# A change to a kernel

A Trainium2 kernel in Tile. Each change is traced through the code before it is run; then its result is given, and at the end why.

## The inputs

From the reference program:

~~~python
D_MODEL = 1024
BATCH = 1
SEQ = 512
DEPTH = 1
HEAD_DIM = 64
FOX_HEADS = 4
FOX_W = FOX_HEADS * HEAD_DIM
CONV_W = 256
CONV_K = 3
MLSTM_HEADS = 4
MLSTM_W = MLSTM_HEADS * HEAD_DIM
MLSTM_CHUNK = 64
SWA_Q_HEADS = 8
SWA_KV_HEADS = 2
SWA_W = SWA_Q_HEADS * HEAD_DIM
SWA_KV_W = SWA_KV_HEADS * HEAD_DIM
WINDOW = 128
Q_BLOCK = 128
REL_BUCKETS = 32
REL_MAX_DIST = 128
N_BRANCH = 4
D_FF = -(-8 * D_MODEL // (3 * 256)) * 256
EPS = 1e-6
SPLIT_SIZES = (FOX_W, FOX_W, FOX_W, FOX_HEADS,
               CONV_W, CONV_W, CONV_W,
               MLSTM_W, MLSTM_W, MLSTM_W, MLSTM_HEADS, MLSTM_HEADS, MLSTM_W,
               SWA_W, SWA_KV_W, SWA_KV_W,
               N_BRANCH * D_MODEL)
IN_COLS = sum(SPLIT_SIZES)
kernel_name = 'hybrid_fox_conv_mlstm_swa_block'
_drawn_inputs = setup_inputs
def setup_inputs(seed: int = 0) -> dict:
    key = jax.random.key(seed)
    ks = jax.random.split(key, 24)
    def nrm(k, shape, scale):
        return jax.random.normal(k, shape, jnp.float32) * scale
    return {
        'x': nrm(ks[0], (BATCH, SEQ, D_MODEL), 1.0),
        'rel_bias': nrm(ks[1], (REL_BUCKETS, SWA_Q_HEADS), 0.5),
        'attn_norm': 1.0 + nrm(ks[2], (DEPTH, D_MODEL), 0.05),
        'w_in': nrm(ks[3], (DEPTH, D_MODEL, IN_COLS), D_MODEL ** -0.5),
        'fox_f_bias': 3.0 + nrm(ks[4], (DEPTH, FOX_HEADS), 1.0),
        'fox_q_gain': 1.0 + nrm(ks[5], (DEPTH, HEAD_DIM), 0.05),
        'fox_k_gain': 1.0 + nrm(ks[6], (DEPTH, HEAD_DIM), 0.05),
        'conv_w': nrm(ks[7], (DEPTH, CONV_K, CONV_W), CONV_K ** -0.5),
        'mlstm_i_bias': nrm(ks[8], (DEPTH, MLSTM_HEADS), 0.1),
        'mlstm_f_bias': 4.0 + nrm(ks[9], (DEPTH, MLSTM_HEADS), 1.0),
        'mlstm_h_gain': 1.0 + nrm(ks[10], (DEPTH, MLSTM_W), 0.05),
        'swa_q_gain': 1.0 + nrm(ks[11], (DEPTH, HEAD_DIM), 0.05),
        'swa_k_gain': 1.0 + nrm(ks[12], (DEPTH, HEAD_DIM), 0.05),
        'swa_sinks': nrm(ks[13], (DEPTH, SWA_Q_HEADS), 1.0),
        'w_fox_out': nrm(ks[14], (DEPTH, FOX_W, D_MODEL), FOX_W ** -0.5),
        'w_conv_out': nrm(ks[15], (DEPTH, CONV_W, D_MODEL), CONV_W ** -0.5),
        'w_mlstm_out': nrm(ks[16], (DEPTH, MLSTM_W, D_MODEL), MLSTM_W ** -0.5),
        'w_swa_out': nrm(ks[17], (DEPTH, SWA_W, D_MODEL), SWA_W ** -0.5),
        'w_merge_out': nrm(ks[18], (DEPTH, D_MODEL, D_MODEL), D_MODEL ** -0.5),
        'ffn_norm': 1.0 + nrm(ks[19], (DEPTH, D_MODEL), 0.05),
        'w_gate': nrm(ks[20], (DEPTH, D_MODEL, D_FF), D_MODEL ** -0.5),
        'w_up': nrm(ks[21], (DEPTH, D_MODEL, D_FF), D_MODEL ** -0.5),
        'w_down': nrm(ks[22], (DEPTH, D_FF, D_MODEL), D_FF ** -0.5),
    }
def setup_inputs(seed=0):
    import zlib
    import numpy as np
    out = dict(_drawn_inputs(seed))
    spreads = {}
    factors = {'fox_q_gain': 7.141,
     'fox_k_gain': 7.031,
     'mlstm_i_bias': 64.0,
     'mlstm_h_gain': 4.112,
     'swa_q_gain': 8.0,
     'swa_k_gain': 8.0,
     'swa_sinks': 200.0,
     'rel_bias': 3.178}
    for name, (base, spread) in spreads.items():
        noise = np.random.default_rng([zlib.crc32(name.encode()), seed]).standard_normal(out[name].shape)
        drawn = base * np.exp(spread * noise) if base else spread * noise
        out[name] = __import__('jax').numpy.asarray(drawn.astype(out[name].dtype))
    for name, factor in factors.items():
        out[name] = (out[name] * factor).astype(out[name].dtype)
    return out
~~~

## The kernel

This version passes the check below. Parts that the changes do not touch are left out, as marked.

~~~python
from contextlib import ExitStack
import concourse.bass as bass
import concourse.tile as tile
from concourse import mybir
from concourse.masks import make_identity
from concourse._compat import with_exitstack
F32 = mybir.dt.float32
F32R = mybir.dt.float32r
BF16 = mybir.dt.bfloat16
AF = mybir.ActivationFunctionType
ALU = mybir.AluOpType
PSUM = bass.MemoryType.PSUM
DRAM = bass.MemoryType.DRAM
P = 128
D = 1024
NT = 512
NB = NT // P
KO = D // P
HD = 64
DFF = 2816
FB = DFF // P
EPS = 1e-6
NEG = -1.0e30
BIG = 3.0e38
LW = 384
FOX_H, ML_H, SWA_H, SWA_KV = 4, 4, 8, 2
NV = 396
C_AN, C_FN, C_FQ, C_FK, C_SQ, C_SK, C_HG, C_CW, C_GB = 0, 8, 16, 17, 18, 19, 20, 22, 28
N_COL = 29
TUNE = {
    "n_s": 58, "n_wk": 11, "w_raw": 4, "w_buf": 4, "w_ahead": 4, "mm": 4,
    "norm_lag": 18, "fox_p": 6, "fox_t": 4, "fox_v": 6, "swa_p": 10, "swa_t": 3, "swa_v": 5, "swa_d": 0,
    "ml_p": 4, "ml_v": 3, "ml_n": 8, "warm": 7, "xn_0": 3, "xn_p": 3,
}
@with_exitstack
def kernel_body(
    ctx: ExitStack,
    tc: tile.TileContext,
    xT: bass.AP,
    cols: bass.AP,
    sinks: bass.AP,
    rel_bias: bass.AP,
    onehot: bass.AP,
    w_tok: bass.AP,
    w_str: bass.AP,
    outT: bass.AP,
):
    nc = tc.nc
    const = ctx.enter_context(tc.tile_pool(name="const", bufs=1))
    big = ctx.enter_context(tc.tile_pool(name="big", bufs=1))
    psum = ctx.enter_context(tc.tile_pool(name="psum", bufs=1, space=PSUM))
    dram = ctx.enter_context(tc.tile_pool(name="dram", bufs=1, space=DRAM))
    N_S, N_WK = TUNE["n_s"], TUNE["n_wk"]
    W_RAW, W_BUF, W_AHEAD = TUNE["w_raw"], TUNE["w_buf"], TUNE["w_ahead"]
    def s_tile(name, dt=F32):
        return big.tile([P, NT], dt, tag="s", name=name, bufs=N_S)
    def wk(name, dt=F32):
        return big.tile([P, NT], dt, tag="wk", name=name, bufs=N_WK)
    def ps_mm(name):
        return psum.tile([P, NT], F32, tag="mm", name=name, bufs=TUNE["mm"])
    def ps_at(name):
        return psum.tile([P, NT], F32, tag="at", name=name, bufs=8 - TUNE["mm"])
    def small(name, n):
        return big.tile([P, n], F32, tag=f"sm{n}", name=name, bufs=4)
    nc.scalar.preload_act_table_set("natural_log_exp_and_others")
    col = const.tile([P, N_COL], F32, name="col")
    xc, wr = [], []
    for ko in range(KO):
        xc.append(wk(f"xc{ko}"))
        nc.sync.dma_start(xc[ko], xT[ko * P:(ko + 1) * P, :])
        if ko % 2 == 0:
            wr.append(big.tile([P, 2 * NV], F32, tag="wraw", name=f"wnr{ko}", bufs=W_RAW))
# ... lines 73 to 78 left out
    ident = const.tile([P, P], F32, name="ident")
    make_identity(nc, ident)
    ident_bf = const.tile([P, P], BF16, name="ident_bf")
    nc.gpsimd.tensor_copy(ident_bf, ident)
    ones = const.tile([P, 2], F32, name="ones")
    nc.gpsimd.memset(ones, 1.0)
    ones_r = const.tile([P, P], F32R, name="ones_r")
    nc.gpsimd.memset(ones_r.bitcast(F32), 1.0)
    blk = const.tile([P, P], F32R, name="blk")
# ... lines 88 to 90 left out
    mask_f = const.tile([P, P], F32, name="mask_f")
# ... lines 92 to 96 left out
    mask_bf = const.tile([P, P], BF16, name="mask_bf")
    nc.gpsimd.tensor_copy(mask_bf, mask_f)
    qgain = const.tile([P, 2], F32, name="qgain")
    nc.gpsimd.tensor_scalar(qgain[:, 0:1], col[:, C_FQ:C_FQ + 1], HD ** -0.5, None, op0=ALU.mult)
    nc.gpsimd.tensor_scalar(qgain[:, 1:2], col[:, C_SQ:C_SQ + 1], HD ** -0.5, None, op0=ALU.mult)
    def nc_table(name):
        tc.keep_in_program_order(nc.scalar.preload_act_table_set(name))
    def mm3(out, a, b, start, stop):
        nc.tensor.matmul(out, a[0], b[0], start=start, stop=False)
        nc.tensor.matmul(out, a[0], b[1], start=False, stop=False)
        nc.tensor.matmul(out, a[1], b[0], start=False, stop=stop)
    def split(hi, lo, src):
        nc.scalar.copy(hi, src)
        nc.vector.tensor_tensor(lo, src, hi.bitcast(F32), op=ALU.subtract)
    def scaled_split(hi, lo, src, scale):
        nc.scalar.activation(hi, src, AF.Copy, scale=scale)
        nc.vector.scalar_tensor_tensor(
            lo, src, scale, hi.bitcast(F32), op0=ALU.mult, op1=ALU.subtract)
    def rsqrt(v, out, y0, t):
        nc.scalar.activation(t, v, AF.Ln)
        nc.scalar.activation(y0, t, AF.Exp, scale=-0.5)
        nc.scalar.activation(t, y0, AF.Square)
        nc.vector.scalar_tensor_tensor(t, t, -0.5, v, op0=ALU.mult, op1=ALU.mult)
        nc.vector.scalar_tensor_tensor(out, t, 1.5, y0, op0=ALU.add, op1=ALU.mult)
    n_w = w_str.shape[0]
    stream = {"raw": 0, "split": 0, "raws": [], "ready": []}
    def w_load():
        i = stream["raw"]
        if i < n_w:
            stream["raw"] = i + 1
            raw = big.tile([P, 2 * NT], F32, tag="wraw", name=f"wr{i}", bufs=W_RAW)
            nc.sync.dma_start(raw, w_str[i])
            stream["raws"].append(raw)
    def w_split():
        i = stream["split"]
        if i >= n_w:
            return
        stream["split"] = i + 1
        while stream["raw"] <= min(i + W_RAW - 1, n_w - 1):
            w_load()
        hi = big.tile([P, 2 * NT], F32R, tag="whi", name=f"wh{i}", bufs=W_BUF)
        lo = big.tile([P, 2 * NT], F32R, tag="wlo", name=f"wl{i}", bufs=W_BUF)
        split(hi, lo, stream["raws"][i])
        for h in (slice(0, NT), slice(NT, 2 * NT)):
            stream["ready"].append((hi[:, h], lo[:, h]))
    def w_take():
        while len(stream["ready"]) <= W_AHEAD and stream["split"] < n_w:
            w_split()
        return stream["ready"].pop(0)
    def w_blk(w, j, n=P):
        return w[0][:, j * n:(j + 1) * n], w[1][:, j * n:(j + 1) * n]
    background, deferred = [], []
    pace = {"period": 4, "count": 0}
    def later(steps, fn):
        deferred.append([steps, fn])
    def bg():
        while background:
            try:
                next(background[0])
                return
            except StopIteration:
                background.pop(0)
    def tick():
        for d in deferred:
            d[0] -= 1
        due = [d for d in deferred if d[0] <= 0]
        for d in due:
            deferred.remove(d)
            d[1]()
        pace["count"] += 1
        if pace["count"] >= pace["period"] and not deferred:
            pace["count"] = 0
            bg()
    def flush(keep=0):
        while deferred:
            deferred.pop(0)[1]()
        while len(background) > keep:
            bg()
    warm = const.tile([P, NT], BF16, name="warm")
    nc.vector.memset(warm, 0.0)
    pw = ps_mm("warm_ps")
    for _ in range(TUNE["warm"]):
        nc.tensor.matmul(pw, warm[:, 0:P], warm, start=True, stop=True)
    xg = []
    ssq = wk("ssq")
    ps_n = [ps_at(f"psn{t}") for t in range(NB)]
    for ko in range(KO):
        g = col[:, C_AN + ko:C_AN + ko + 1]
        xh, xl = s_tile(f"xh{ko}", F32R), s_tile(f"xl{ko}", F32R)
        scaled_split(xh, xl, xc[ko], g)
        xg.append((xh, xl))
        half = slice((ko % 2) * NV, (ko % 2) * NV + NV)
        if ko % 2 == 0:
            wnh = big.tile([P, 2 * NV], F32R, tag="whi", name=f"wnh{ko}", bufs=W_BUF)
            wnl = big.tile([P, 2 * NV], F32R, tag="wlo", name=f"wnl{ko}", bufs=W_BUF)
            if ko:
                split(wnh, wnl, wr[ko // 2])
        if ko < 2:
            split(wnh[:, half], wnl[:, half], wr[0][:, half])
        wh, wl = wnh[:, half], wnl[:, half]
        for t in range(NB):
            tb = slice(t * P, (t + 1) * P)
            mm3(ps_n[t][:, 0:NV], (xh[:, tb], xl[:, tb]), (wh, wl), ko == 0, ko == KO - 1)
        if ko == 0:
            nc.scalar.activation(ssq, xc[ko], AF.Square)
        else:
            sq = wk(f"xsq{ko}")
            nc.scalar.activation(sq, xc[ko], AF.Square)
            nc.gpsimd.tensor_tensor(ssq, ssq, sq, op=ALU.add)
    rb_ = s_tile("r_b")
    epsv = s_tile("epsv")
    rcol = const.tile([P, NB], F32, name="rcol")
    def norm_rows(ssq, r_out, epsv_out, tag):
        pv = ps_mm(f"pv_{tag}")
        h, l = wk(f"sh_{tag}", F32R), wk(f"sl_{tag}", F32R)
        nc.vector.tensor_copy(h, ssq)
        nc.vector.tensor_tensor(l, ssq, h.bitcast(F32), op=ALU.subtract)
        nc.tensor.matmul(pv, ones_r, h, start=True, stop=False)
        nc.tensor.matmul(pv, ones_r, l, start=False, stop=True)
        v = wk(f"v_{tag}")
        nc.vector.tensor_scalar(v, pv, 1.0 / D, EPS, op0=ALU.mult, op1=ALU.add)
        if epsv_out is not None:
            nc.vector.tensor_scalar(epsv_out, v, EPS, None, op0=ALU.mult)
        rsqrt(v, r_out, wk(f"y0_{tag}"), wk(f"t_{tag}"))
    pc = ps_mm("pc")
    pcv = pc[:, 0:2 * NB].rearrange("p (t c) -> p t c", c=2)
    for t in range(NB):
        nc.tensor.matmul(pcv[:, t, :], ssq[:, t * P:(t + 1) * P], ones[:, 0:2], start=True, stop=True)
    vc, yc, tcl = small("vc", 4), small("yc", 4), small("tcl", 4)
    nc.vector.tensor_scalar(vc, pcv[:, :, 0], 1.0 / D, EPS, op0=ALU.mult, op1=ALU.add)
    rsqrt(vc, rcol, yc, tcl)
    norm_rows(ssq, rb_, epsv, "a")
    snk = const.tile([P, SWA_H], F32, name="snk")
    nc.sync.dma_start(snk, bass.AP(sinks.tensor, sinks.offset, [[0, P], [1, SWA_H]]))
    rb = const.tile([33, SWA_H], F32, name="rb")
    nc.gpsimd.memset(rb, NEG)
    nc.sync.dma_start(rb[0:32, :], rel_bias)
    oh = const.tile([33, LW], F32, name="oh")
    nc.sync.dma_start(oh, onehot)
    nsnk = const.tile([P, SWA_H], F32, name="nsnk")
    nc.gpsimd.tensor_scalar(nsnk, snk, -1.0, None, op0=ALU.mult)
    vf = [s_tile(f"vf{t}", F32R) for t in range(NB)]
    vs2 = [s_tile(f"vs{i}", F32R) for i in range(2)]
    vs = [vs2[t // 2][:, (t % 2) * 256:(t % 2) * 256 + 256] for t in range(NB)]
    gc = wk("gc")
    nc.gpsimd.memset(gc[:, 0:NB * 96], 0.0)
    gcv = gc[:, 0:NB * 96].rearrange("p (t g) -> p t g", g=96)
    for t in range(NB):
        r1 = rcol[:, t:t + 1]
        for v, c0, n in ((vf[t], 0, FOX_H), (vs[t], 256, SWA_KV)):
            vv = v.rearrange("p (h u d) -> p h u d", h=n, u=2)
            src = ps_n[t][:, c0:c0 + n * HD].rearrange("p (h d) -> p h d", h=n)
            scaled_split(vv[:, :, 0, :], vv[:, :, 1, :], src, r1)
        gdst = gcv[:, t, :].rearrange("p (a b) -> p a b", b=32)[:, :, 0:4]
        nc.vector.tensor_scalar(
            gdst, ps_n[t][:, 384:396].rearrange("p (a b) -> p a b", b=4), r1, None, op0=ALU.mult)
    d_rows = dram.tile([12, NT], F32, name="d_rows")
    acol = const.tile([P, NB, 4], F32, name="acol")
    negc, negm, gexp = [], [], []
    def bcast_row(name, row, part=P):
        t = s_tile(name)
        nc.scalar.dma_start(t, bass.AP(d_rows.tensor, d_rows.offset + row * NT, [[0, P], [1, NT]]))
        return t
    def gate_rows():
        yield
        pg = ps_at("pg")
# ... lines 263 to 273 left out
        on = wk("g_on")
# ... lines 275 to 284 left out
        nc.vector.tensor_copy(ai[32:36], u[64:68])
        nc.vector.tensor_tensor(ai[32:36], ai[32:36], c[32:36], op=ALU.subtract)
        m = wk("g_m")
        nc.vector.tensor_tensor_scan(m[32:36], on[32:36], ai[32:36], 0.0, op0=ALU.mult, op1=ALU.max)
        nc.vector.tensor_tensor(u[32:36], c[32:36], m[32:36], op=ALU.add)
        nc.scalar.activation(u[32:36], u[32:36], AF.Exp, scale=-1.0)
        nc.scalar.dma_start(d_rows[8:12], u[32:36])
        nc.vector.tensor_scalar(m[32:36], m[32:36], -1.0, None, op0=ALU.mult)
        nc.scalar.dma_start(d_rows[4:8], m[32:36])
        yield
        pa = ps_at("pa")
        for t in range(NB):
            nc.tensor.transpose(pa[:, t * 64:(t + 1) * 64], ai[0:64, t * P:(t + 1) * P], ident[0:64, 0:64])
        nc.vector.tensor_copy(acol, pa[:, 0:256].rearrange("p (t c) -> p t c", c=64)[:, :, 32:36])
        yield
    def ml_rows():
        for hh in range(ML_H):
            negm.append(bcast_row(f"negm{hh}", 4 + hh))
        for p in range(2):
            t = s_tile(f"gexp{p}")
            for j in range(2):
                nc.scalar.dma_start(
                    t[j * HD:(j + 1) * HD],
                    bass.AP(d_rows.tensor, d_rows.offset + (8 + 2 * p + j) * NT, [[0, HD], [1, NT]]))
            gexp.append(t)
    d_line = dram.tile([P, SWA_H, LW], F32, name="d_line")
    biasw = []
    def swa_bias_line():
        pl = ps_at("pl")
        nc.tensor.matmul(pl[0:SWA_H, 0:LW], rb, oh, start=True, stop=True)
        ln = wk("ln")
        nc.vector.tensor_copy(ln[0:SWA_H, 0:LW], pl[0:SWA_H, 0:LW])
        src = ln[0:SWA_H, 0:LW]
        src = bass.AP(src.tensor, src.offset, [src.ap[0], [0, P], [1, LW]])
        nc.scalar.dma_start(d_line.rearrange("p h w -> h p w"), src)
        yield
    def swa_bias_load():
        for i in range(4):
            t = s_tile(f"bw{i}")
            nc.scalar.dma_start(
                t.rearrange("p (h k) -> p h k", h=2),
                bass.AP(d_line.tensor, d_line.offset + 127 + 2 * i * LW,
                        [[SWA_H * LW - 1, P], [LW, 2], [1, 256]]))
            biasw.append(t)
    xn = []
    def normed_input(ko):
        t = wk(f"xs{ko}")
        nc.sync.dma_start(t, xT[ko * P:(ko + 1) * P, :])
        nc.gpsimd.tensor_tensor(t, t, rb_, op=ALU.mult)
        h, l = s_tile(f"xnh{ko}", F32R), s_tile(f"xnl{ko}", F32R)
        scaled_split(h, l, t, col[:, C_AN + ko:C_AN + ko + 1])
        xn.append((h, l))
    def proj(name, moving=None):
        ps = ps_mm(name)
        mv = moving or xn
        for ko in range(KO):
            if ko % 4 == 0:
                w = w_take()
            mm3(ps, w_blk(w, ko % 4), mv[ko], ko == 0, ko == KO - 1)
            tick()
        return ps
    def q_stack(name, src, scale=1.0):
        out = []
        for j in range(2):
            own, oth = slice(j * HD, j * HD + HD), slice(HD - j * HD, P - j * HD)
            t = s_tile(f"{name}q{j}", F32R)
            if scale == 1.0:
                split(t[own], t[oth], src[own])
            else:
                scaled_split(t[own], t[oth], src[own], scale)
            out.append(t)
        return out
    def k_stack(name, src):
        out = []
        for j in range(2):
            own, oth = slice(j * HD, j * HD + HD), slice(HD - j * HD, P - j * HD)
            a, b = s_tile(f"{name}a{j}", F32R), s_tile(f"{name}b{j}", F32R)
            nc.scalar.copy(a[own], src[own])
            nc.vector.tensor_copy(a[oth], a.bitcast(F32)[own])
            nc.vector.tensor_tensor(b[own], src[own], a.bitcast(F32)[own], op=ALU.subtract)
            nc.vector.tensor_copy(b[oth], b.bitcast(F32)[own])
            out.append((a, b))
        return out
    def head_normed(name, ps, gain, eps, then):
        qg, sq = s_tile(f"{name}g"), s_tile(f"{name}s")
        nc.scalar.activation(sq, ps, AF.Square)
        nc.scalar.activation(qg, ps, AF.Copy, scale=gain)
        s2 = sum_split(name, sq)
        later(TUNE["norm_lag"], lambda: head_normed_rest(name, qg, sq, s2, eps, then))
    def sum_split(name, sq):
        h, l = s_tile(f"{name}u", F32R), s_tile(f"{name}w", F32R)
        nc.vector.tensor_copy(h, sq)
        nc.gpsimd.tensor_tensor(l, sq, h.bitcast(F32), op=ALU.subtract)
        return h, l
    def head_sums(pm, s2):
        nc.tensor.matmul(pm, blk, s2[0], start=True, stop=False)
        nc.tensor.matmul(pm, blk, s2[1], start=False, stop=True)
    def head_normed_rest(name, qg, sq, s2, eps, then):
        pm = ps_at(f"{name}m")
        head_sums(pm, s2)
        v, y0 = wk(f"{name}v"), wk(f"{name}y")
        if eps is None:
            nc.vector.tensor_scalar(v, pm, 1.0 / HD, EPS, op0=ALU.mult, op1=ALU.add)
        else:
            nc.vector.scalar_tensor_tensor(v, pm, 1.0 / HD, eps, op0=ALU.mult, op1=ALU.add)
        rsqrt(v, sq, y0, sq)
        nc.gpsimd.tensor_tensor(qg, qg, sq, op=ALU.mult)
        then(qg)
    y = {}
    def pt_split(name, src, n):
        h, l = wk(f"{name}h", F32R), wk(f"{name}l", F32R)
        split(h[:, 0:n], l[:, 0:n], src)
        return h, l
    def staged(items, *stages):
        for i in range(len(items) + max(lag for lag, _ in stages)):
            for lag, fn in reversed(stages):
                if 0 <= i - lag < len(items):
                    fn(*items[i - lag])
            yield
# ... lines 404 to 422 left out
        def transposes(h, b):
            c0, n = b * P, NT - b * P
            pt = ps_at(f"ft{h}_{b}")
            for qt in range(b, NB):
                nc.tensor.transpose(
                    pt[:, (qt - b) * P:(qt - b + 1) * P], prob[h, qt][:, c0:c0 + P], ident)
            trans[h, b] = pt_split(f"fx{h}_{b}", pt[:, 0:n], n)
# ... lines 430 to 449 left out
    def swa_attention():
        ysw = []
        for g in range(SWA_KV):
            t = [big.tile([P, 2, NT], F32R, tag="ysw", name=f"ys{n}{g}", bufs=4) for n in "hl"]
# ... lines 454 to 456 left out
        def keys(b):
            return (0, 1) if b == 0 else ((b - 1) * P, 2)
# ... lines 459 to 495 left out
        def transposes(b, g):
            pp = prob.pop((b, g))
            for kk in range(keys(b)[1]):
                pt = ps_at(f"sx{b}_{g}_{kk}")
                for e in range(4):
                    c0 = (e % 2) * 256 + kk * P
                    nc.tensor.transpose(pt[:, e * P:(e + 1) * P], pp[e // 2][:, c0:c0 + P], ident)
                trans[b, g, kk] = pt_split(f"sy{b}_{g}_{kk}", pt, NT)
        def values(b, g):
            k0, nk = keys(b)
            po = ps_at(f"so{b}_{g}")
            for kk in range(nk):
                vv = vs[k0 // P + kk][:, g * P:(g + 1) * P]
                th = trans.pop((b, g, kk))
                nc.tensor.matmul(po, vv, th[0], start=kk == 0, stop=False)
                nc.tensor.matmul(po, vv, th[1], start=False, stop=kk == nk - 1)
            tmp, ys = wk(f"sv{b}_{g}"), wk(f"sw{b}_{g}")
            nc.scalar.copy(tmp[0:HD], po[HD:P])
            pov, tmv = (t.rearrange("p (i j t) -> p i j t", i=2, j=2) for t in (po, tmp))
            ysv = ys[:, 0:256].rearrange("p (i t) -> p i t", i=2)
            for j in range(2):
                nc.vector.tensor_tensor(ysv[j * HD:(j + 1) * HD], pov[0:HD, :, j, :], tmv[0:HD, :, j, :], op=ALU.add)
            yh, yl = ysw[g]
            tb = slice(b * P, (b + 1) * P)
            split(yh[:, :, tb], yl[:, :, tb], ysv)
        items = [(b, g) for b in range(NB) for g in range(SWA_KV)]
        yield from staged(items, (0, scores), (TUNE["swa_t"], transposes), (TUNE["swa_v"], values))
    def ml_attention(pair):
        weights, outs, hs = {}, {}, {}
        def scores(h, b):
            q2, (ka, kb) = mq[h // 2][h % 2], mk[h // 2][h % 2]
            c0, n = b * P, NT - b * P
            ps = ps_at(f"ms{h}_{b}")
            nc.tensor.matmul(ps[:, 0:n], ka[:, c0:c0 + P], q2[:, c0:NT], start=True, stop=False)
            nc.tensor.matmul(ps[:, 0:n], kb[:, c0:c0 + P], q2[:, c0:NT], start=False, stop=True)
            e = wk(f"me{h}_{b}")
            nc.vector.tensor_scalar(e[:, 0:n], negm[h][:, c0:NT], acol[:, b, h:h + 1], 0.0,
                                    op0=ALU.add, op1=ALU.min)
            nc.scalar.activation(e[:, 0:n], e[:, 0:n], AF.Exp)
            nc.gpsimd.affine_select(
                out=e[:, 0:P], in_=e[:, 0:P], pattern=[[1, P]], compare_op=ALU.is_ge,
                fill=0.0, base=0, channel_multiplier=-1)
            nc.vector.tensor_tensor(e[:, 0:n], ps[:, 0:n], e[:, 0:n], op=ALU.mult)
            weights[h, b] = pt_split(f"mx{h}_{b}", e[:, 0:n], n)
        def values(h, b):
            p = h // 2
            c0, n = b * P, NT - b * P
            if b == 0:
                outs[h] = ps_at(f"mo{h}")
            po, th, vv = outs[h], weights.pop((h, b)), vm[b]
            mm3(po[:, c0:NT], (vv[0][:, h * P:(h + 1) * P], vv[1][:, h * P:(h + 1) * P]),
                (th[0][:, 0:n], th[1][:, 0:n]), b == 0, b == NB - 1)
            if b < NB - 1 or h % 2 == 0:
                return
            pe, po = outs[h - 1], outs[h]
            dn, hh, sq = wk(f"mdn{p}"), wk(f"mh{p}"), wk(f"msq{p}")
            nc.scalar.activation(dn[0:HD], pe[HD:P], AF.Abs)
            nc.scalar.activation(dn[HD:P], po[0:HD], AF.Abs)
            nc.vector.tensor_tensor(dn, dn, gexp[p], op=ALU.max)
            for t in range(NB):
                nc.vector.reciprocal(dn[:, t * P:(t + 1) * P], dn[:, t * P:(t + 1) * P])
            nc.vector.tensor_tensor(hh[0:HD], pe[0:HD], dn[0:HD], op=ALU.mult)
            nc.vector.tensor_tensor(hh[HD:P], po[HD:P], dn[HD:P], op=ALU.mult)
            nc.scalar.activation(sq, hh, AF.Square)
            hs[p] = (dn, hh, sq, sum_split(f"ms{p}", sq))
        def normed(h, b):
            if b < NB - 1 or h % 2 == 0:
                return
            p = h // 2
            dn, hh, sq, s2 = hs[p]
            pm = ps_at(f"mpm{p}")
            head_sums(pm, s2)
            v = wk(f"mv{p}")
            nc.vector.tensor_scalar(v, pm, 1.0 / HD, EPS, op0=ALU.mult, op1=ALU.add)
            rsqrt(v, sq, dn, sq)
            nc.vector.scalar_tensor_tensor(hh, hh, col[:, C_HG + p:C_HG + p + 1], sq, op0=ALU.mult, op1=ALU.mult)
            nc.vector.scalar_tensor_tensor(hh, mo[p], 1.0, hh, op0=ALU.add, op1=ALU.mult)
            yh, yl = s_tile(f"ymh{p}", F32R), s_tile(f"yml{p}", F32R)
            scaled_split(yh, yl, hh, 0.5)
            y["mlstm"].append((yh, yl))
        items = [(2 * pair + j, b) for j in range(2) for b in range(NB)]
        yield from staged(items, (0, scores), (TUNE["ml_v"], values), (TUNE["ml_n"], normed))
    y["fox"], y["conv"], y["swa"], y["mlstm"] = [], [], [], []
    fq, fk, sq_, sk, mq, mk, mo, vm = [], [], [], [], [], [], [], []
# ... lines 580 to 586 left out
        ps = proj(f"pfk{p}", xg)
        head_normed(f"fk{p}", ps, col[:, C_FK:C_FK + 1], epsv, lambda k, p=p: fk.append(k_stack(f"fk{p}", k)))
        ps = proj(f"pfq{p}", xg)
        head_normed(f"fq{p}", ps, qgain[:, 0:1], epsv, lambda q, p=p: fq.append(q_stack(f"fq{p}", q)))
    for p in range(2):
        ps = proj(f"pcu{p}")
        u = wk(f"cu{p}")
        nc.scalar.copy(u, ps)
        ps = proj(f"pcc{p}")
        z = wk(f"cz{p}")
        nc.vector.tensor_tensor(z, ps, u, op=ALU.mult)
# ... lines 598 to 601 left out
        nc.scalar.activation(u, z, AF.Copy, scale=cw[2])
        nc.vector.scalar_tensor_tensor(u[:, 1:], z[:, :-1], cw[1], u[:, 1:], op0=ALU.mult, op1=ALU.add)
        nc.vector.scalar_tensor_tensor(u[:, 2:], z[:, :-2], cw[0], u[:, 2:], op0=ALU.mult, op1=ALU.add)
        ps = proj(f"pcb{p}")
        nc.vector.tensor_tensor(u, ps, u, op=ALU.mult)
        yh, yl = s_tile(f"ych{p}", F32R), s_tile(f"ycl{p}", F32R)
# ... lines 608 to 610 left out
    merged = []
    def gated(br, last, period=0, then=None):
        ys = y[br]
        nk = len(ys)
        per = 4 // nk
        w_out = None
        for d in range(KO):
            if d % per == 0:
                w_out = w_take()
            pg = proj(f"g{br}{d}")
            po = ps_mm(f"o{br}{d}")
            for k in range(nk):
                mm3(po, w_blk(w_out, (d % per) * nk + k), ys[k], k == 0, k == nk - 1)
                tick()
            t = wk(f"t{br}{d}")
            nc.scalar.activation(t, pg, AF.Tanh, scale=0.5)
            if acc[d] is None:
                acc[d] = s_tile(f"acc{d}")
                nc.vector.scalar_tensor_tensor(acc[d], t, 1.0, po, op0=ALU.add, op1=ALU.mult)
            else:
                nc.vector.scalar_tensor_tensor(t, t, 1.0, po, op0=ALU.add, op1=ALU.mult)
                nc.gpsimd.tensor_tensor(acc[d], acc[d], t, op=ALU.add)
            if last:
                mh, ml = s_tile(f"mgh{d}", F32R), s_tile(f"mgl{d}", F32R)
                scaled_split(mh, ml, acc[d], 0.5)
                merged.append((mh, ml))
            if d == TUNE["swa_d"] and then is not None:
                pace["period"] = period
                background.append(then())
    gated("conv", False)
    flush()
    swa_bias_load()
    nc_table("natural_log_exp_and_others")
    ps = proj("psk")
    head_normed("sk", ps, col[:, C_SK:C_SK + 1], None, lambda k: sk.extend(k_stack("sk", k)))
    for p in range(4):
        ps = proj(f"psq{p}")
        head_normed(f"sq{p}", ps, qgain[:, 1:2], None, lambda q, p=p: sq_.append(q_stack(f"sq{p}", q)))
    gated("fox", False, TUNE["swa_p"], swa_attention)
    wv = [w_take() for _ in range(4)]
    for t in range(NB):
        ps = ps_mm(f"pmv{t}")
        tb = slice(t * P, (t + 1) * P)
        for ko in range(KO):
            w = wv[ko // 2]
            mm3(ps[:, 0:256], (xn[ko][0][:, tb], xn[ko][1][:, tb]), w_blk(w, ko % 2, 256), ko == 0, ko == KO - 1)
            if ko % 2:
                tick()
        vh, vl = s_tile(f"vmh{t}", F32R), s_tile(f"vml{t}", F32R)
        vhv, vlv = (v.rearrange("p (g u d) -> p g u d", g=2, u=4) for v in (vh, vl))
        nc.gpsimd.memset(vhv[:, :, 1:3, :].bitcast(F32), 1.0)
        nc.gpsimd.memset(vlv[:, :, 1:3, :].bitcast(F32), 0.0)
        src = ps[:, 0:256].rearrange("p (g u d) -> p g u d", g=2, u=2)
        for j in range(2):
            split(vhv[:, :, 3 * j, :], vlv[:, :, 3 * j, :], src[:, :, j, :])
        vm.append((vh, vl))
    ml_rows()
    for p in range(2):
        ps = proj(f"pmk{p}")
        mk.append(k_stack(f"mk{p}", ps))
        ps = proj(f"pmq{p}")
        mq.append(q_stack(f"mq{p}", ps, HD ** -0.5))
        ps = proj(f"pmo{p}")
        t = s_tile(f"mo{p}")
        nc.scalar.activation(t, ps, AF.Tanh, scale=0.5)
        mo.append(t)
        if p == 0:
            flush()
            pace["period"] = TUNE["ml_p"]
        background.append(ml_attention(p))
    gated("swa", False)
    flush()
    gated("mlstm", True)
    x2, x2g = [], []
    ssq2 = wk("ssq2")
    for d in range(KO):
        xr = wk(f"xr{d}")
        nc.scalar.dma_start(xr, xT[d * P:(d + 1) * P, :])
        ps = proj(f"mg{d}", merged)
        t = s_tile(f"x2_{d}")
        nc.vector.tensor_tensor(t, ps, xr, op=ALU.add)
        x2.append(t)
        xh, xl = s_tile(f"x2h{d}", F32R), s_tile(f"x2l{d}", F32R)
        scaled_split(xh, xl, t, col[:, C_FN + d:C_FN + d + 1])
        x2g.append((xh, xl))
        if d == 0:
            nc.scalar.activation(ssq2, t, AF.Square)
        else:
            sq = wk(f"x2sq{d}")
            nc.scalar.activation(sq, t, AF.Square)
            nc.gpsimd.tensor_tensor(ssq2, ssq2, sq, op=ALU.add)
    r2 = s_tile("r2")
    act = []
    for f in range(FB):
        pg = proj(f"fg{f}", x2g)
        if f == 0:
            norm_rows(ssq2, r2, None, "f")
        pu = proj(f"fu{f}", x2g)
        gt, ut = wk(f"gt{f}"), wk(f"ut{f}")
        nc.vector.tensor_tensor(gt, pg, r2, op=ALU.mult)
        nc.scalar.activation(gt, gt, AF.Silu)
        nc.vector.tensor_tensor(ut, pu, r2, op=ALU.mult)
        nc.gpsimd.tensor_tensor(ut, ut, gt, op=ALU.mult)
        ah, al = s_tile(f"ah{f}", F32R), s_tile(f"al{f}", F32R)
        split(ah, al, ut)
        act.append((ah, al))
    w, j = None, 0
    for d in range(KO):
        ps = ps_mm(f"dn{d}")
        for f in range(FB):
            if j % 4 == 0:
                w = w_take()
            mm3(ps, w_blk(w, j % 4), act[f], f == 0, f == FB - 1)
            j += 1
        o = wk(f"o{d}")
        n = NT // 2 if d == KO - 1 else NT
        for c in range(0, NT, n):
            nc.vector.tensor_tensor(o[:, c:c + n], ps[:, c:c + n], x2[d][:, c:c + n], op=ALU.add)
            nc.sync.dma_start(outT[d * P:(d + 1) * P, c:c + n], o[:, c:c + n])
_INS = ["xT", "cols", "sinks", "rel_bias", "onehot", "w_tok", "w_str"]
_OUTS = [((D, NT), "float32")]
_TC = {"schedule_with_timeline_sim": True}
def _layout(inputs):
    import numpy as np
    i = {k: np.asarray(v) for k, v in inputs.items()}
    f32 = i["x"].dtype
    w_in = i["w_in"][0]
    sizes = [("fq", 256), ("fk", 256), ("fv", 256), ("ff", 4), ("cu", 256), ("cb", 256), ("cc", 256),
             ("mq", 256), ("mk", 256), ("mv", 256), ("mi", 4), ("mf", 4), ("mo", 256),
             ("sq", 512), ("sk", 128), ("sv", 128), ("g", 4096)]
    part, o = {}, 0
    for n, s in sizes:
        part[n] = w_in[:, o:o + s]
        o += s
    def blocks(w):
        k, m = w.shape
        return w.reshape(k // P, P, m // P, P).transpose(2, 1, 0, 3).reshape(m // P, P, k)
    def out_blocks(w):
        k, m = w.shape
        b = blocks(w)
        n = NT // k
        return b.reshape(m // P // n, n, P, k).transpose(0, 2, 1, 3).reshape(m // P // n, P, NT)
    w_tok = np.concatenate([part["fv"], part["sv"], part["ff"], part["mf"], part["mi"]], axis=1)
    w_tok = w_tok.reshape(KO // 2, 2, P, NV).transpose(0, 2, 1, 3).reshape(KO // 2, P, 2 * NV)
    B = {n: blocks(part[n]) for n in ("fq", "fk", "cu", "cb", "cc", "mq", "mk", "mo", "sq", "sk", "g")}
    seq = []
    def add(*tiles):
        for t in tiles:
            seq.extend(t.reshape(P, -1, NT).transpose(1, 0, 2))
# ... lines 760 to 763 left out
    def gates(br, w):
        ob = out_blocks(w)
        per = NT // w.shape[0]
        for d in range(KO):
            if d % per == 0:
                add(ob[d // per])
            add(B["g"][br * KO + d])
# ... lines 771 to 783 left out
    w_str = np.stack(seq).reshape(-1, 2, P, NT).transpose(0, 2, 1, 3).reshape(-1, P, 2 * NT)
# ... lines 785 to 787 left out
    for c, n in ((C_FQ, "fox_q_gain"), (C_FK, "fox_k_gain"), (C_SQ, "swa_q_gain"), (C_SK, "swa_k_gain")):
        cols[:, c] = np.tile(i[n][0], 2)
# ... lines 790 to 794 left out
    oh = np.zeros((33, LW), np.float32)
# ... lines 796 to 807 left out
def kernel(**inputs):
# ... lines 809 to 816 left out
    for name in _INS:
        a = _np.ascontiguousarray(laid[name])
        arrays[f"in_{name}_dram"] = a
        args.append(nc.dram_tensor(f"in_{name}_dram", a.shape, _mybir.dt.from_np(a.dtype), kind="ExternalInput").ap())
    for i, (shape, dtype) in enumerate(_OUTS):
        dt = _mybir.dt.from_np(_np.dtype(dtype))
        args.append(nc.dram_tensor(f"out_{i}_dram", shape, dt, kind="ExternalOutput").ap())
# ... lines 824 to 829 left out
~~~

## The check

Each version is built for the chip and then run in the instruction-level simulator with its race detector on. The run must end, and the outputs must be finite and agree with the reference within bounds. A version can fail by a data race, a semaphore race, a deadlock, NaN or inf, wrong values, a read of memory that it has not written, or a refusal by the build. The simulator fills memory that was never written with NaN and refuses most reads of bytes that still belong to an earlier tile. Tile gives a tile its slot at its first write; tiles of one tag take their slots in the order in which the code first writes them, while other ready work may be reordered; a deadlock over slots is found when the kernel is built.

## Change 1, to the kernel above

~~~diff
--- before.py
+++ after.py
@@ -25,10 +25,12 @@
 LW = 384
 FOX_H, ML_H, SWA_H, SWA_KV = 4, 4, 8, 2
 NV = 396
+MG0, FF0, DN0 = 65, 73, 117
+MG_ORDER = (0, 4, 1, 5, 2, 6, 3, 7)
 C_AN, C_FN, C_FQ, C_FK, C_SQ, C_SK, C_HG, C_CW, C_GB = 0, 8, 16, 17, 18, 19, 20, 22, 28
 N_COL = 29
 TUNE = {
-    "n_s": 58, "n_wk": 11, "w_raw": 4, "w_buf": 4, "w_ahead": 4, "mm": 4,
+    "n_s": 59, "n_wk": 11, "w_raw": 4, "w_buf": 4, "w_ahead": 4, "mm": 4,
     "norm_lag": 18, "fox_p": 6, "fox_t": 4, "fox_v": 6, "swa_p": 10, "swa_t": 3, "swa_v": 5, "swa_d": 0,
     "ml_p": 4, "ml_v": 3, "ml_n": 8, "warm": 7, "xn_0": 3, "xn_p": 3,
 }
@@ -118,14 +120,15 @@
         nc.scalar.activation(t, y0, AF.Square)
         nc.vector.scalar_tensor_tensor(t, t, -0.5, v, op0=ALU.mult, op1=ALU.mult)
         nc.vector.scalar_tensor_tensor(out, t, 1.5, y0, op0=ALU.add, op1=ALU.mult)
-    n_w = w_str.shape[0]
+    order = list(range(MG0)) + [MG0 + d for d in MG_ORDER]
+    n_w = len(order)
     stream = {"raw": 0, "split": 0, "raws": [], "ready": []}
     def w_load():
         i = stream["raw"]
         if i < n_w:
             stream["raw"] = i + 1
             raw = big.tile([P, 2 * NT], F32, tag="wraw", name=f"wr{i}", bufs=W_RAW)
-            nc.sync.dma_start(raw, w_str[i])
+            nc.sync.dma_start(raw, w_str[order[i]])
             stream["raws"].append(raw)
     def w_split():
         i = stream["split"]
@@ -172,7 +175,7 @@
             deferred.pop(0)[1]()
         while len(background) > keep:
             bg()
-    warm = const.tile([P, NT], BF16, name="warm")
+    warm = s_tile("warm", BF16)
     nc.vector.memset(warm, 0.0)
     pw = ps_mm("warm_ps")
     for _ in range(TUNE["warm"]):
@@ -207,7 +210,7 @@
     epsv = s_tile("epsv")
     rcol = const.tile([P, NB], F32, name="rcol")
     def norm_rows(ssq, r_out, epsv_out, tag):
-        pv = ps_mm(f"pv_{tag}")
+        pv = (ps_mm if tag == "a" else ps_at)(f"pv_{tag}")
         h, l = wk(f"sh_{tag}", F32R), wk(f"sl_{tag}", F32R)
         nc.vector.tensor_copy(h, ssq)
         nc.vector.tensor_tensor(l, ssq, h.bitcast(F32), op=ALU.subtract)
@@ -231,7 +234,7 @@
     rb = const.tile([33, SWA_H], F32, name="rb")
     nc.gpsimd.memset(rb, NEG)
     nc.sync.dma_start(rb[0:32, :], rel_bias)
-    oh = const.tile([33, LW], F32, name="oh")
+    oh = s_tile("oh")[0:33, 0:LW]
     nc.sync.dma_start(oh, onehot)
     nsnk = const.tile([P, SWA_H], F32, name="nsnk")
     nc.gpsimd.tensor_scalar(nsnk, snk, -1.0, None, op0=ALU.mult)
@@ -307,24 +310,22 @@
                     t[j * HD:(j + 1) * HD],
                     bass.AP(d_rows.tensor, d_rows.offset + (8 + 2 * p + j) * NT, [[0, HD], [1, NT]]))
             gexp.append(t)
-    d_line = dram.tile([P, SWA_H, LW], F32, name="d_line")
+    d_line = dram.tile([SWA_H, LW], F32, name="d_line")
     biasw = []
     def swa_bias_line():
         pl = ps_at("pl")
         nc.tensor.matmul(pl[0:SWA_H, 0:LW], rb, oh, start=True, stop=True)
         ln = wk("ln")
         nc.vector.tensor_copy(ln[0:SWA_H, 0:LW], pl[0:SWA_H, 0:LW])
-        src = ln[0:SWA_H, 0:LW]
-        src = bass.AP(src.tensor, src.offset, [src.ap[0], [0, P], [1, LW]])
-        nc.scalar.dma_start(d_line.rearrange("p h w -> h p w"), src)
+        nc.scalar.dma_start(d_line, ln[0:SWA_H, 0:LW])
         yield
     def swa_bias_load():
         for i in range(4):
             t = s_tile(f"bw{i}")
             nc.scalar.dma_start(
                 t.rearrange("p (h k) -> p h k", h=2),
-                bass.AP(d_line.tensor, d_line.offset + 127 + 2 * i * LW,
-                        [[SWA_H * LW - 1, P], [LW, 2], [1, 256]]))
+                bass.AP(d_line.tensor, d_line.offset + 2 * i * LW,
+                        [[1, P], [LW, 2], [1, 256]]))
             biasw.append(t)
     xn = []
     def normed_input(ko):
@@ -343,12 +344,20 @@
             mm3(ps, w_blk(w, ko % 4), mv[ko], ko == 0, ko == KO - 1)
             tick()
         return ps
-    def q_stack(name, src, scale=1.0):
+    def rev(t):
+        n = t.shape[-1]
+        return bass.AP(t.tensor, t.offset + P - 1, [t.ap[0], [P, n // P], [-1, P]])
+    def q_stack(name, src, scale=1.0, falling=False):
         out = []
         for j in range(2):
             own, oth = slice(j * HD, j * HD + HD), slice(HD - j * HD, P - j * HD)
             t = s_tile(f"{name}q{j}", F32R)
-            if scale == 1.0:
+            if falling:
+                s3 = src[own].rearrange("p (b t) -> p b t", t=P)
+                hi, lo = rev(t[own]), rev(t[oth])
+                nc.scalar.copy(hi, s3)
+                nc.vector.tensor_tensor(lo, s3, rev(t.bitcast(F32)[own]), op=ALU.subtract)
+            elif scale == 1.0:
                 split(t[own], t[oth], src[own])
             else:
                 scaled_split(t[own], t[oth], src[own], scale)
@@ -516,8 +525,8 @@
             for j in range(2):
                 nc.vector.tensor_tensor(ysv[j * HD:(j + 1) * HD], pov[0:HD, :, j, :], tmv[0:HD, :, j, :], op=ALU.add)
             yh, yl = ysw[g]
-            tb = slice(b * P, (b + 1) * P)
-            split(yh[:, :, tb], yl[:, :, tb], ysv)
+            ysr = bass.AP(ysv.tensor, ysv.offset + P - 1, [ysv.ap[0], ysv.ap[1], [-1, P]])
+            split(yh[:, :, b * P:(b + 1) * P], yl[:, :, b * P:(b + 1) * P], ysr)
         items = [(b, g) for b in range(NB) for g in range(SWA_KV)]
         yield from staged(items, (0, scores), (TUNE["swa_t"], transposes), (TUNE["swa_v"], values))
     def ml_attention(pair):
@@ -645,7 +654,7 @@
     head_normed("sk", ps, col[:, C_SK:C_SK + 1], None, lambda k: sk.extend(k_stack("sk", k)))
     for p in range(4):
         ps = proj(f"psq{p}")
-        head_normed(f"sq{p}", ps, qgain[:, 1:2], None, lambda q, p=p: sq_.append(q_stack(f"sq{p}", q)))
+        head_normed(f"sq{p}", ps, qgain[:, 1:2], None, lambda q, p=p: sq_.append(q_stack(f"sq{p}", q, falling=True)))
     gated("fox", False, TUNE["swa_p"], swa_attention)
     wv = [w_take() for _ in range(4)]
     for t in range(NB):
@@ -681,52 +690,204 @@
     gated("swa", False)
     flush()
     gated("mlstm", True)
-    x2, x2g = [], []
+    ff_raw, ff_op = {}, {}
+    def ff_load(f):
+        if f >= FB:
+            return
+        r1 = big.tile([P, 2, NT], F32, tag="wraw", name=f"fr{f}", bufs=W_RAW)
+        r2_ = big.tile([P, 2, NT], F32, tag="wraw", name=f"fs{f}", bufs=W_RAW)
+        src = w_str[FF0 + 2 * f:FF0 + 2 * f + 2]
+        nc.sync.dma_start(r1, src[:, :, 0:NT].rearrange("i p c -> p i c"))
+        nc.sync.dma_start(r2_, src[:, :, NT:].rearrange("i p c -> p i c"))
+        ff_raw[f] = (r1, r2_)
+    def ff_sums(f):
+        if f >= FB:
+            return
+        r1, r2_ = ff_raw[f]
+        ta = big.tile([P, 2, NT], F32, tag="ysw", name=f"fta{f}", bufs=4)
+        t4 = big.tile([P, 2, NT], F32, tag="ysw", name=f"ftb{f}", bufs=4)
+        sub = lambda o, p, q: nc.gpsimd.tensor_tensor(o, p, q, op=ALU.subtract)
+        sub(ta[:, 0], r1[:, 1], r1[:, 0])
+        sub(ta[:, 1], r2_[:, 1], r1[:, 1])
+        sub(r1[:, 1], r2_[:, 1], ta[:, 0])
+        sub(t4[:, 0], r2_[:, 0], r1[:, 1])
+        ff_raw[f] = (r1, ta, r2_, t4[:, 0:1])
+    def ff_split(f, j):
+        if f >= FB:
+            return
+        src = ff_raw[f][j]
+        n = src.shape[1]
+        hi = big.tile([P, 2, NT], F32R, tag="whi", name=f"fh{f}_{j}", bufs=W_BUF)
+        lo = big.tile([P, 2, NT], F32R, tag="wlo", name=f"fl{f}_{j}", bufs=W_BUF)
+        split(hi[:, 0:n], lo[:, 0:n], src)
+        names = (("b11", "t2"), ("t1", "t3"), ("b21", "b22"), ("t4",))[j]
+        for i, nm in enumerate(names):
+            ff_op[f, nm] = (hi[:, i], lo[:, i])
+    HT = NT // 2
+    x2 = [None] * KO
+    xg_f = [None] * KO
+    left = {n: [None] * 4 for n in ("a11", "a12", "a22", "s1", "s2", "s3", "s4")}
+    a11 = [[s_tile(f"a11{n}{i}", F32R) for n in "hl"] for i in range(2)]
     ssq2 = wk("ssq2")
-    for d in range(KO):
+    def left_pair(k):
+        lo_, hi_ = xg_f[k], xg_f[k + 4]
+        ss = [s_tile(f"ls{k}{i}") for i in range(2)]
+        sv = [ss[i // 2][:, (i % 2) * HT:(i % 2) * HT + HT] for i in range(4)]
+        t1, t2 = slice(0, HT), slice(HT, NT)
+        nc.gpsimd.tensor_tensor(sv[0], lo_[:, t2], hi_[:, t2], op=ALU.add)
+        nc.gpsimd.tensor_tensor(sv[1], sv[0], lo_[:, t1], op=ALU.subtract)
+        nc.gpsimd.tensor_tensor(sv[2], lo_[:, t1], lo_[:, t2], op=ALU.subtract)
+        nc.gpsimd.tensor_tensor(sv[3], hi_[:, t1], sv[1], op=ALU.subtract)
+        c = slice((k % 2) * HT, (k % 2) * HT + HT)
+        h, l = a11[k // 2]
+        split(h[:, c], l[:, c], lo_[:, t1])
+        left["a11"][k] = (h[:, c], l[:, c])
+        h, l = s_tile(f"a2h{k}", F32R), s_tile(f"a2l{k}", F32R)
+        split(h, l, hi_)
+        left["a12"][k], left["a22"][k] = (h[:, t1], l[:, t1]), (h[:, t2], l[:, t2])
+        for i in range(2):
+            h, l = s_tile(f"lh{k}{i}", F32R), s_tile(f"ll{k}{i}", F32R)
+            split(h, l, ss[i])
+            left[f"s{2 * i + 1}"][k], left[f"s{2 * i + 2}"][k] = (h[:, t1], l[:, t1]), (h[:, t2], l[:, t2])
+    for n, d in enumerate(MG_ORDER):
         xr = wk(f"xr{d}")
         nc.scalar.dma_start(xr, xT[d * P:(d + 1) * P, :])
         ps = proj(f"mg{d}", merged)
         t = s_tile(f"x2_{d}")
         nc.vector.tensor_tensor(t, ps, xr, op=ALU.add)
-        x2.append(t)
-        xh, xl = s_tile(f"x2h{d}", F32R), s_tile(f"x2l{d}", F32R)
-        scaled_split(xh, xl, t, col[:, C_FN + d:C_FN + d + 1])
-        x2g.append((xh, xl))
-        if d == 0:
+        x2[d] = t
+        xg_f[d] = wk(f"xgf{d}")
+        nc.scalar.activation(xg_f[d], t, AF.Copy, scale=col[:, C_FN + d:C_FN + d + 1])
+        if n == 0:
             nc.scalar.activation(ssq2, t, AF.Square)
         else:
             sq = wk(f"x2sq{d}")
             nc.scalar.activation(sq, t, AF.Square)
             nc.gpsimd.tensor_tensor(ssq2, ssq2, sq, op=ALU.add)
+        if n % 2:
+            left_pair(d - 4)
+        if n == 4:
+            ff_load(0)
+        if n == 5:
+            ff_sums(0)
+        if n == 6:
+            ff_load(1)
+            ff_split(0, 0)
+            ff_split(0, 1)
+        if n == 7:
+            ff_split(0, 2)
+            ff_split(0, 3)
     r2 = s_tile("r2")
-    act = []
-    for f in range(FB):
-        pg = proj(f"fg{f}", x2g)
+    def product(ps, w, a, start, stop):
+        for k in range(4):
+            wb = slice(k * P, (k + 1) * P)
+            (wh, wl), (ah, al) = w, left[a][k]
+            nc.tensor.matmul(ps, wh[:, wb], ah, start=start and k == 0, stop=False, skip_group_check=True)
+            nc.tensor.matmul(ps, wh[:, wb], al, start=False, stop=False, skip_group_check=True)
+            nc.tensor.matmul(ps, wl[:, wb], ah, start=False, stop=stop and k == 3, skip_group_check=True)
+    HB = FB // 2
+    CUT = ((0, 6), (6, 5))
+    dn = {"load": 0, "split": 0, "raw": {}, "op": {}}
+    dn_list = [(p, d, c) for p in range(2) for d in range(KO) for c in range(2)]
+    def dn_load():
+        i = dn["load"]
+        dn["load"] = i + 1
+        p, d, c = dn_list[i]
+        at, n = (d * FB + p * HB + CUT[c][0]) * P, CUT[c][1] * P
+        raw = big.tile([P, 2 * NT], F32, tag="wraw", name=f"dr{i}", bufs=W_RAW)
+        done = 0
+        while done < n:
+            t, o = divmod(at + done, 2 * NT)
+            m = min(n - done, 2 * NT - o)
+            nc.sync.dma_start(raw[:, done:done + m], w_str[DN0 + t, :, o:o + m])
+            done += m
+        dn["raw"][i] = raw
+    def dn_split(to):
+        while dn["split"] < to:
+            i = dn["split"]
+            while dn["load"] < min(to + 1, len(dn_list)):
+                dn_load()
+            dn["split"] = i + 1
+            n = CUT[dn_list[i][2]][1] * P
+            hi = big.tile([P, 2 * NT], F32R, tag="whi", name=f"dh{i}", bufs=W_BUF)
+            lo = big.tile([P, 2 * NT], F32R, tag="wlo", name=f"dl{i}", bufs=W_BUF)
+            split(hi[:, 0:n], lo[:, 0:n], dn["raw"].pop(i)[:, 0:n])
+            dn["op"][i] = (hi, lo)
+    def unit(f, ahead):
+        op = lambda n: ff_op.pop((f, n))
+        bA, bB, bC = ps_mm(f"fa{f}")[:, 0:HT], ps_at(f"fb{f}")[:, 0:HT], ps_mm(f"fc{f}")[:, 0:HT]
+        gt, ut = wk(f"gt{f}"), wk(f"ut{f}")
+        t1, t2 = slice(0, HT), slice(HT, NT)
+        ahead[0]()
+        product(bA, op("b11"), "a11", True, True)
+        nc.scalar.copy(gt[:, t2], bA)
+        product(bB, op("t2"), "s2", True, True)
+        nc.vector.tensor_tensor(ut[:, t1], gt[:, t2], bB, op=ALU.add)
+        ahead[1]()
+        product(bC, op("t1"), "s1", True, True)
         if f == 0:
             norm_rows(ssq2, r2, None, "f")
-        pu = proj(f"fu{f}", x2g)
-        gt, ut = wk(f"gt{f}"), wk(f"ut{f}")
-        nc.vector.tensor_tensor(gt, pg, r2, op=ALU.mult)
+        product(bB, op("t3"), "s3", False, True)
+        nc.vector.tensor_tensor(ut[:, t2], gt[:, t2], bB, op=ALU.add)
+        nc.vector.tensor_tensor(ut[:, t2], ut[:, t2], bC, op=ALU.add)
+        ahead[2]()
+        product(bA, op("b21"), "a12", False, True)
+        product(bB, op("t4"), "a22", False, True)
+        nc.vector.tensor_tensor(gt[:, t2], gt[:, t2], bB, op=ALU.add)
+        nc.gpsimd.tensor_tensor(gt[:, t2], gt[:, t2], r2[:, t2], op=ALU.mult)
+        nc.vector.tensor_tensor(gt[:, t1], bA, r2[:, t1], op=ALU.mult)
         nc.scalar.activation(gt, gt, AF.Silu)
-        nc.vector.tensor_tensor(ut, pu, r2, op=ALU.mult)
+        product(bC, op("b22"), "s4", False, True)
+        nc.vector.tensor_tensor(ut[:, t1], ut[:, t1], bC, op=ALU.add)
+        ahead[3]()
         nc.gpsimd.tensor_tensor(ut, ut, gt, op=ALU.mult)
         ah, al = s_tile(f"ah{f}", F32R), s_tile(f"al{f}", F32R)
         split(ah, al, ut)
-        act.append((ah, al))
-    w, j = None, 0
-    for d in range(KO):
-        ps = ps_mm(f"dn{d}")
-        for f in range(FB):
-            if j % 4 == 0:
-                w = w_take()
-            mm3(ps, w_blk(w, j % 4), act[f], f == 0, f == FB - 1)
-            j += 1
-        o = wk(f"o{d}")
-        n = NT // 2 if d == KO - 1 else NT
-        for c in range(0, NT, n):
-            nc.vector.tensor_tensor(o[:, c:c + n], ps[:, c:c + n], x2[d][:, c:c + n], op=ALU.add)
-            nc.sync.dma_start(outT[d * P:(d + 1) * P, c:c + n], o[:, c:c + n])
+        return ah, al
+    def next_unit(f):
+        def loads():
+            if f + 1 != HB:
+                ff_load(f + 1)
+            ff_sums(f)
+        def rest():
+            ff_split(f, 2)
+            ff_split(f, 3)
+        return loads, lambda: ff_split(f, 0), lambda: ff_split(f, 1), rest
+    def next_down(p):
+        i = p * 2 * KO
+        return (lambda: dn_load()), (lambda: dn_split(i + 1)), (lambda: dn_split(i + 2)), (lambda: None)
+    for p in range(2):
+        act = []
+        for f in range(p * HB, p * HB + HB):
+            act.append(unit(f, next_unit(f + 1) if f + 1 < p * HB + HB else next_down(p)))
+        for d in range(KO):
+            ps = ps_mm(f"dn{p}_{d}")
+            for c in range(2):
+                i = (p * KO + d) * 2 + c
+                dn_split(min(i + 3, (p + 1) * 2 * KO))
+                if p == 0 and i == 10:
+                    ff_load(HB)
+                if p == 0 and i == 12:
+                    ff_sums(HB)
+                if p == 0 and i == 14:
+                    ff_split(HB, 0)
+                    ff_load(HB + 1)
+                w = dn["op"].pop(i)
+                for j in range(CUT[c][1]):
+                    f = CUT[c][0] + j
+                    mm3(ps, w_blk(w, j), act[f], f == 0, f == HB - 1)
+            if p == 0 and d == KO - 1:
+                for j in range(1, 4):
+                    ff_split(HB, j)
+            o = wk(f"o{p}_{d}")
+            n = NT // 2 if p and d == KO - 1 else NT
+            for c in range(0, NT, n):
+                nc.vector.tensor_tensor(o[:, c:c + n], ps[:, c:c + n], r2[:, c:c + n], op=ALU.mult)
+                if p == 0:
+                    nc.gpsimd.tensor_tensor(x2[d], x2[d], o, op=ALU.add)
+                else:
+                    nc.vector.tensor_tensor(o[:, c:c + n], o[:, c:c + n], x2[d][:, c:c + n], op=ALU.add)
+                    nc.sync.dma_start(outT[d * P:(d + 1) * P, c:c + n], o[:, c:c + n])
 _INS = ["xT", "cols", "sinks", "rel_bias", "onehot", "w_tok", "w_str"]
 _OUTS = [((D, NT), "float32")]
 _TC = {"schedule_with_timeline_sim": True}
~~~

### Trace

1. Hunks in diff order.
- Constants: `MG0, FF0, DN0 = 65, 73, 117`, `MG_ORDER`; `n_s` 58 to 59.
- Stream: `order` of 73 entries, loads `w_str[order[i]]`.
- `warm` moves from const to tag "s".
- `norm_rows`: "f" takes a bank of tag "at".
- `oh` moves to tag "s".
- `d_line` shrinks to [8, 384]; bias loads get partition step 1.
- `rev` and `falling` in `q_stack`; `ysr` in the SWA `values`; the `psq` call passes `falling=True`.
- Tail: merge blocks reordered, seven-product gate/up units, down projection in two halves. Tags wraw, whi, wlo, ysw, s, wk, mm and at are touched.

2. Do the stream constants match the layout? In NT-wide chunks: ten projections take 20, conv gating 4+16, sk/sq 10, fox gating 20, `wv` 4, mk/mq/mo 12, swa gating 8+16, mlstm gating 20. The sum is 130, so 65 tiles. The eight merge tiles end at 73, 44 gate/up tiles end at 117, and 22 down tiles follow. Part of `_layout` is left out, but the old consumer read in exactly this order. Merge trip n=1 uses `w_str[69]`, block d=4, as its `mg4` requires.

3. SBUF space: one more "s" slot costs 2048 bytes; `warm` returns 1024 and `oh` 1536. Use falls by 512 bytes. The "ysw", "wraw", "whi" and "wlo" tiles keep 4 KiB each.

4. Is the SWA bias right? The old address was 127 − q + k in each head's row; the new one is p + k, so p = 127 − q. The largest index is 127+255 = 382, inside 384. `d_line` is written fully by `dma_start(d_line, ln[0:SWA_H, 0:LW])` before the loads.

5. Queries must therefore be reversed inside each block. `rev` starts at +127 with `[P, 4], [-1, P]`: destination block b, position 127 − t receives query t. Both `hi` and `lo` use it, and the subtraction reads `rev(t.bitcast(F32)[own])`, the same order. The two SBUF inputs share partitions `own`; as the Trainium skill's VectorE page advises, they start in one quadrant. The scale was 1.0 before too, so `falling` drops nothing.

6. Is the order restored? `transposes` and `values` carry the reversed column unchanged; `ysr` has offset +127 and step −1 under `ysv.ap[1]` = [128, 2], so column t of `yh` gets position 127 − t. `scores` and part of `swa_attention` are left out; a row-dependent mask there cannot be seen, while the printed bias line carries NEG by itself. Restored, on the printed lines.

7. Is the seven-product algebra right? Let A11, A21 be low-K t1, t2 and A12, A22 high-K; B11, B12 be gate and up low-K, B21, B22 high-K. `left_pair` gives S1=A21+A22, S2=S1−A11, S3=A11−A21, S4=A12−S2. `ff_sums` gives T1=B12−B11, T3=B22−B12, then `r1[:, 1]`=B22−T1=T2 after the last use of B12, and t4=B21−T2. The names in `ff_split` match: (b11,t2), (t1,t3), (b21,b22), t4.

8. The unit: bA=M1, copied to gt t2. bB=S2T2, so ut t1=M1+M6. bB adds S3T3, and ut t2 adds bC=S1T1: up t2 is correct. bA adds A12B21: gate t1. bB adds A22·t4: gate t2 = M1+M6+M7+A22(B21−T2), correct. bC adds S4B22: up t1 = M1+M6+M5+M3, correct. The up part lacks `r2`; the down output is multiplied by `r2` per token, which is the same factor. `r2` is written in `norm_rows` in unit 0 before its first read.

9. Can a later `start=False` overwrite? The PSUM page of the Trainium skill says bits stay set after the last-flag until a `first_mm` in that bank. bA, bB, bC each own a bank; only `k == 0` of the opening product starts. pv is another "at" tile. Reads between products are synchronised by Tile. Each VectorE instruction takes at most one PSUM input, and GpSimd operands (`gt`, `r2`, `ut`, `o`, `x2`) are SBUF.

10. whi/wlo, four slots. At n=6 and n=7, fh0_0..3 follow the slots of stream tiles 69..72, each consumed by then. In unit f, `ahead[1]` needs (b11,t2) spent, `ahead[2]` (t1,t3), `ahead[3]` (b21,b22) and t4: all precede in PE order. Unit 10 puts dh0, dh1 at the same points. In the down loop, split i+2 takes the slot of i−2. At i=14, fh11_0 takes dh12's, then j=1..3 take dh13..dh15 after d=7.

11. wraw, four slots. At n=4, fr0/fs0 follow 69 and 70, already split. At i=10, dr13 is live and fr11, fs11 join; at i=11 dr14 makes four; at i=12 dr15 replaces dr13; at i=13 `min(to + 1, 32)` loads dr16, replacing dr14. dr16 then stays through units 11–21. At i=14, `ff_split(HB, 0)` frees fr11, so dr16, fs11, fr12, fs12 fill the tag.

12. Does dr16 cause a deadlock? In unit 11, fr13 takes fs11's slot, and fs13 must await the release of fr12. That comes from `ff_split(12, 0)`, which needs fr12, fs12, sums 12 and whi slot fh11_0, none behind fs13. Thus only loading is delayed. Unit 20 loads nothing (f=22). In unit 21, `dn_load` reads index 17, and `dn_split(17)` pops raw 16: present. The last trip has load=split=32.

13. Tag "s" at the end: x2 8, r2 1, a11 4, a2 8, S pairs 16, giving 37; eleven act pairs add 22: 59, exactly the limit. During merge: merged 16 + 8 + 4 + 8 + 16 + 2 = 54. Act pairs for p=1 take slots whose last matmuls precede them. Early on, `oh` is the one extra long-lived tile and matches the one extra slot; `warm` dies after its matmuls. In unit 0 wk holds near 8 of 11 (ssq2, gt, ut, five in `norm_rows`).

14. Down indices: p=1,d=7,c=1: at=(154+11+6)·128=21888, tile 21, offset 384, 640 columns, ending at 1024. d=0,p=0,c=1: at=768; 256 columns from tile 0, 384 from tile 1. Only columns 0:n are split and used. x2 is accumulated at p=0 and stored at p=1.

15. ysw: fta0/ftb0 reuse swa output tiles after `gated("swa")`; later pairs follow two units back. No open slot wait remains there.

16. No fault was found. The riskiest new access is the reversed write and read of SWA queries; the matching `ysr` with step −1 closes it. The tightest resource is the "s" tag at 59 of 59, closed by the count in step 13. Residual risk lies in the unseen `scores` lines and builder acceptance of `skip_group_check` and negative steps. The forecast is a pass.

Verdict before the run: it passes the check (chance of passing: 83 in 100).

### Result

The version passed the check. It also gave the right result on a Trainium2 chip.

## Why change 1 passed

A near version deadlocked:

~~~text
DeadlockException: Deadlock detected!
Tile pv_a_319 (needed by I-324, InstMatmult from kernel.py::217) is waiting for a slot of tag 'at' of pool 'psum' (bufs=4); all of that tag's slots are held by psn0_130, psn1_131, psn2_132, psn3_133.
Tile wh8_792 (needed by I-794, InstTensorCopy from kernel.py::111) is waiting for a slot of tag 'whi' of pool 'big' (bufs=4); all of that tag's slots are held by wh4_517, wh5_596, wh6_670, wh7_732.
Tile wr12_864 (needed by I-865, InstDMACopy from kernel.py::131) is waiting for a slot of tag 'wraw' of pool 'big' (bufs=4); all of that tag's slots are held by wr10_730, wr11_790, wr8_594, wr9_668.
[cut]
~~~

From that version to this one (the hunks that bear on the fault; 9 others are left out):

~~~diff
--- before.py
+++ after.py
@@ -211,5 +211,5 @@
     rcol = const.tile([P, NB], F32, name="rcol")
     def norm_rows(ssq, r_out, epsv_out, tag):
-        pv = ps_at(f"pv_{tag}")
+        pv = (ps_mm if tag == "a" else ps_at)(f"pv_{tag}")
         h, l = wk(f"sh_{tag}", F32R), wk(f"sl_{tag}", F32R)
         nc.vector.tensor_copy(h, ssq)
~~~

The near version broke at the bank that `norm_rows` takes in its first call. When `norm_rows(ssq, rb_, epsv, "a")` runs, `ps_n = [ps_at(f"psn{t}") for t in range(NB)]` holds all four slots of tag "at". Those tiles are read last by the later loop that writes `vf`, `vs` and `gc`.

The near version wrote `pv = ps_at(f"pv_{tag}")`. Its message says so directly: `pv_a_319` waits for tag 'at', held by `psn0_130` to `psn3_133`.

The readers of `ps_n` take their scale from `rcol`, which comes from `pc` on tag "mm", so they need no data from `pv`. The cycle likely closes through slot order. `epsv` and `rb_` are tag "s" tiles first written from `pv`, and `vf` is of that tag and is first written later in the code. By the stated rule, that tiles of one tag are first written in code order, `vf` cannot be written, so `ps_n` is not released. The message does not name `vf`. The waits of `wh8_792` and `wr12_864` are likely downstream.

`(ps_mm if tag == "a" else ps_at)` puts `pv_a` in "mm", as the earlier passing kernel did, and only the "f" call, long after `ps_n` is spent, uses "at". The seven-product algebra and the reversed SWA order also hold on the printed lines.

The trace in hindsight. Steps 7 and 8 carried the values: the products and sums recount correctly. Steps 10 to 13 carried the slots: 37 + 22 = 59 in tag "s", four in "wraw". The place where the near version broke was not tested: step 1 notes that "f" takes "at" and step 9 calls `pv` "another "at" tile", but no step asks why "a" must stay in "mm" while `psn0` to `psn3` fill the other tag. The pass forecast was therefore right with that risk left open.

Step 6 rested on left-out lines of `scores`, step 2 partly on `_layout`; step 16 left `skip_group_check` and negative steps open. The pass settles these doubts for the simulator and build, and the reported chip run shows the right result there too.

To carry over. When a change moves a PSUM tile to another tag in a helper called more than once, check at each call which tiles hold every slot of that tag, and whether their last readers write tiles that must, in tag order, follow one computed from the moved tile.
